# Rework of the instruction ordering where an output projection hands over to the next projection: the tensor-engine order of the first chunk, the issue of the residual adds and splits, and the lead of the pair generator

A Trainium2 kernel in Tile, reviewed for correctness before it was run.

## The reference

~~~python
import jax, jax.numpy as jnp
from jax import lax
import numpy as np
D_MODEL = 2048
BATCH = 1
SEQ = 256
DEPTH = 2
HEAD_DIM = 128
Q_BLOCK = 128
GRID_W = 64
ROPE_THETA = 10000.0
NORM_EPS = 1e-6
NEG_INF = -1e30
A_HEADS = 8
DILATED_BRANCHES = ((128, 1), (512, 4), (2048, 16))
B_Q_HEADS = 8
B_KV_HEADS = 2
B_GROUP = B_Q_HEADS // B_KV_HEADS
C_HEADS = 16
C_Q_RANK = 512
C_KV_RANK = 512
C_NOPE_DIM = 128
C_ROPE_DIM = 64
C_V_DIM = 128
D_FF = 5632
CONV_WIDTH = 3
A_QKV_COLS = 3 * A_HEADS * HEAD_DIM
B_Q_COLS = B_Q_HEADS * HEAD_DIM
B_KV_COLS = B_KV_HEADS * HEAD_DIM
IN0_COLS = A_QKV_COLS + B_Q_COLS + 2 * B_KV_COLS
MIX0_WIDTH = (A_HEADS + B_Q_HEADS) * HEAD_DIM
IN1_COLS = C_Q_RANK + C_KV_RANK + C_ROPE_DIM
MIX1_WIDTH = C_HEADS * C_V_DIM
kernel_name = 'hybrid_dilated_gqa_mla_convglu_encoder'
def rms_norm(x, g):
    xf = x.astype(jnp.float32)
    y = xf * lax.rsqrt(jnp.mean(xf * xf, axis=-1, keepdims=True) + NORM_EPS)
    return (y * g.astype(jnp.float32)).astype(x.dtype)
def rope_cos_sin(pos, dim):
    inv = ROPE_THETA ** (-jnp.arange(0, dim, 2, dtype=jnp.float32) / dim)
    ang = pos.astype(jnp.float32)[:, None] * inv[None, :]
    return jnp.cos(ang), jnp.sin(ang)
def apply_rope(x, cos, sin):
    xf = x.astype(jnp.float32)
    half = x.shape[-1] // 2
    x1, x2 = xf[..., :half], xf[..., half:]
    c = cos[None, :, None, :]
    s = sin[None, :, None, :]
    return jnp.concatenate([x1 * c - x2 * s, x2 * c + x1 * s], axis=-1).astype(x.dtype)
def axial_rope(x, row, col):
    half = x.shape[-1] // 2
    xr = apply_rope(x[..., :half], *rope_cos_sin(row, half))
    xc = apply_rope(x[..., half:], *rope_cos_sin(col, half))
    return jnp.concatenate([xr, xc], axis=-1)
def dense_block_attention(q, k, v, scale):
    bsz, seq, hk, grp, dq = q.shape
    dv = v.shape[-1]
    nb = seq // Q_BLOCK
    qb = jnp.swapaxes(q.reshape(bsz, nb, Q_BLOCK, hk, grp, dq), 0, 1)
    def one_block(qi):
        s = jnp.einsum('bqhgd,bkhd->bhgqk', qi, k, preferred_element_type=jnp.float32) * scale
        p = jax.nn.softmax(s, axis=-1)
        return jnp.einsum('bhgqk,bkhd->bqhgd', p.astype(v.dtype), v)
    out = lax.map(one_block, qb)
    return jnp.swapaxes(out, 0, 1).reshape(bsz, seq, hk * grp * dv)
def dilated_attention(q, k, v, scale):
    bsz, seq, heads, hd = q.shape
    nb = seq // Q_BLOCK
    qb = jnp.swapaxes(q.reshape(bsz, nb, Q_BLOCK, heads, hd), 0, 1)
    starts = jnp.arange(nb, dtype=jnp.int32) * Q_BLOCK
    def one_block(args):
        qi, s0 = args
        qpos = s0 + jnp.arange(Q_BLOCK, dtype=jnp.int32)
        outs, lses = [], []
        for (window, dil) in DILATED_BRANCHES:
            reach = window // (2 * dil)
            offs = dil * jnp.arange(-reach, reach + 1, dtype=jnp.int32)
            kpos = qpos[:, None] + offs[None, :]
            valid = (kpos >= 0) & (kpos < seq)
            idx = jnp.clip(kpos, 0, seq - 1)
            kg = k[:, idx]
            vg = v[:, idx]
            s = jnp.einsum('bqhd,bqjhd->bhqj', qi, kg, preferred_element_type=jnp.float32) * scale
            s = jnp.where(valid[None, None], s, NEG_INF)
            m = jnp.max(s, axis=-1, keepdims=True)
            e = jnp.exp(s - m)
            den = jnp.sum(e, axis=-1)
            o = jnp.einsum('bhqj,bqjhd->bqhd', (e / den[..., None]).astype(vg.dtype), vg,
                           preferred_element_type=jnp.float32)
            outs.append(o)
            lses.append(m[..., 0] + jnp.log(den))
        alpha = jax.nn.softmax(jnp.stack(lses, axis=0), axis=0)
        alpha = jnp.transpose(alpha, (0, 1, 3, 2))[..., None]
        return jnp.sum(alpha * jnp.stack(outs, axis=0), axis=0).astype(q.dtype)
    out = lax.map(one_block, (qb, starts))
    return jnp.swapaxes(out, 0, 1).reshape(bsz, seq, heads, hd)
def mixer_dilated_gqa(h, w_in, q_norm, k_norm, w_out, pos, row, col):
    bsz, seq, _ = h.shape
    proj = h @ w_in
    c1 = A_QKV_COLS
    c2 = c1 + B_Q_COLS
    c3 = c2 + B_KV_COLS
    a_qkv = proj[..., :c1].reshape(bsz, seq, 3, A_HEADS, HEAD_DIM)
    b_q = proj[..., c1:c2].reshape(bsz, seq, B_Q_HEADS, HEAD_DIM)
    b_k = proj[..., c2:c3].reshape(bsz, seq, B_KV_HEADS, HEAD_DIM)
    b_v = proj[..., c3:].reshape(bsz, seq, B_KV_HEADS, HEAD_DIM)
    scale = HEAD_DIM ** -0.5
    cos, sin = rope_cos_sin(pos, HEAD_DIM)
    a_q = apply_rope(a_qkv[:, :, 0], cos, sin)
    a_k = apply_rope(a_qkv[:, :, 1], cos, sin)
    o_a = dilated_attention(a_q, a_k, a_qkv[:, :, 2], scale).reshape(bsz, seq, A_HEADS * HEAD_DIM)
    b_q = axial_rope(rms_norm(b_q, q_norm), row, col)
    b_k = axial_rope(rms_norm(b_k, k_norm), row, col)
    b_q = b_q.reshape(bsz, seq, B_KV_HEADS, B_GROUP, HEAD_DIM)
    o_b = dense_block_attention(b_q, b_k, b_v, scale)
    return jnp.concatenate([o_a, o_b], axis=-1) @ w_out
def mixer_mla(h, w_in, q_a_norm, kv_a_norm, w_uq, w_ukv, w_out, pos):
    bsz, seq, _ = h.shape
    c = h @ w_in
    c_q = c[..., :C_Q_RANK]
    c_kv = c[..., C_Q_RANK:C_Q_RANK + C_KV_RANK]
    k_r = c[..., C_Q_RANK + C_KV_RANK:]
    cos, sin = rope_cos_sin(pos, C_ROPE_DIM)
    q = (rms_norm(c_q, q_a_norm) @ w_uq).reshape(bsz, seq, C_HEADS, C_NOPE_DIM + C_ROPE_DIM)
    q = jnp.concatenate([q[..., :C_NOPE_DIM], apply_rope(q[..., C_NOPE_DIM:], cos, sin)], axis=-1)
    kv = (rms_norm(c_kv, kv_a_norm) @ w_ukv).reshape(bsz, seq, C_HEADS, C_NOPE_DIM + C_V_DIM)
    k_nope, v = kv[..., :C_NOPE_DIM], kv[..., C_NOPE_DIM:]
    k_rope = apply_rope(k_r[:, :, None, :], cos, sin)
    k = jnp.concatenate([k_nope, jnp.broadcast_to(k_rope, (bsz, seq, C_HEADS, C_ROPE_DIM))], axis=-1)
    o = dense_block_attention(q[:, :, :, None, :], k, v, (C_NOPE_DIM + C_ROPE_DIM) ** -0.5)
    return o @ w_out
def depthwise_conv3(h, w, b):
    ch = h.shape[-1]
    y = lax.conv_general_dilated(h, w[:, None, :].astype(h.dtype), window_strides=(1,),
                                 padding=((CONV_WIDTH // 2, CONV_WIDTH // 2),),
                                 dimension_numbers=('NWC', 'WIO', 'NWC'),
                                 feature_group_count=ch)
    return y + b.astype(h.dtype)
def conv_glu(h, w_up, conv_w, conv_b, w_down):
    u = h @ w_up
    gate, val = u[..., :D_FF], u[..., D_FF:]
    gate = depthwise_conv3(gate, conv_w, conv_b)
    return (jax.nn.gelu(gate, approximate=False) * val) @ w_down
def setup_inputs(seed: int = 0) -> dict:
    key = jax.random.key(seed)
    ks = jax.random.split(key, 32)
    f32 = jnp.float32
    def w(k, shape, fan_in):
        return jax.random.normal(k, shape, f32) * fan_in ** -0.5
    def gain(k, n):
        return 1.0 + 0.02 * jax.random.normal(k, (n,), f32)
    return {
        'x': jax.random.normal(ks[0], (BATCH, SEQ, D_MODEL), f32),
        'l0_mix_pre': gain(ks[1], D_MODEL),
        'l0_w_in': w(ks[2], (D_MODEL, IN0_COLS), D_MODEL),
        'l0_q_norm': gain(ks[3], HEAD_DIM),
        'l0_k_norm': gain(ks[4], HEAD_DIM),
        'l0_w_out': w(ks[5], (MIX0_WIDTH, D_MODEL), MIX0_WIDTH),
        'l0_mix_post': gain(ks[6], D_MODEL),
        'l0_ffn_pre': gain(ks[7], D_MODEL),
        'l0_w_up': w(ks[8], (D_MODEL, 2 * D_FF), D_MODEL),
        'l0_conv_w': w(ks[9], (CONV_WIDTH, D_FF), CONV_WIDTH),
        'l0_conv_b': 0.02 * jax.random.normal(ks[10], (D_FF,), f32),
        'l0_w_down': w(ks[11], (D_FF, D_MODEL), D_FF),
        'l0_ffn_post': gain(ks[12], D_MODEL),
        'l1_mix_pre': gain(ks[13], D_MODEL),
        'l1_w_in': w(ks[14], (D_MODEL, IN1_COLS), D_MODEL),
        'l1_q_a_norm': gain(ks[15], C_Q_RANK),
        'l1_kv_a_norm': gain(ks[16], C_KV_RANK),
        'l1_w_uq': w(ks[17], (C_Q_RANK, C_HEADS * (C_NOPE_DIM + C_ROPE_DIM)), C_Q_RANK),
        'l1_w_ukv': w(ks[18], (C_KV_RANK, C_HEADS * (C_NOPE_DIM + C_V_DIM)), C_KV_RANK),
        'l1_w_out': w(ks[19], (MIX1_WIDTH, D_MODEL), MIX1_WIDTH),
        'l1_mix_post': gain(ks[20], D_MODEL),
        'l1_ffn_pre': gain(ks[21], D_MODEL),
        'l1_w_up': w(ks[22], (D_MODEL, 2 * D_FF), D_MODEL),
        'l1_conv_w': w(ks[23], (CONV_WIDTH, D_FF), CONV_WIDTH),
        'l1_conv_b': 0.02 * jax.random.normal(ks[24], (D_FF,), f32),
        'l1_w_down': w(ks[25], (D_FF, D_MODEL), D_FF),
        'l1_ffn_post': gain(ks[26], D_MODEL),
    }
def reference(x,
              l0_mix_pre, l0_w_in, l0_q_norm, l0_k_norm, l0_w_out, l0_mix_post,
              l0_ffn_pre, l0_w_up, l0_conv_w, l0_conv_b, l0_w_down, l0_ffn_post,
              l1_mix_pre, l1_w_in, l1_q_a_norm, l1_kv_a_norm, l1_w_uq, l1_w_ukv, l1_w_out,
              l1_mix_post, l1_ffn_pre, l1_w_up, l1_conv_w, l1_conv_b, l1_w_down, l1_ffn_post):
    bsz, seq, _ = x.shape
    rows = seq // GRID_W
    pos = jnp.arange(seq, dtype=jnp.int32)
    row = jnp.repeat(jnp.arange(rows, dtype=jnp.int32), GRID_W)
    col = jnp.tile(jnp.arange(GRID_W, dtype=jnp.int32), rows)
    layers = (
        dict(mix_pre=l0_mix_pre, mixer=(l0_w_in, l0_q_norm, l0_k_norm, l0_w_out), mix_post=l0_mix_post,
             ffn_pre=l0_ffn_pre, ffn=(l0_w_up, l0_conv_w, l0_conv_b, l0_w_down), ffn_post=l0_ffn_post),
        dict(mix_pre=l1_mix_pre, mixer=(l1_w_in, l1_q_a_norm, l1_kv_a_norm, l1_w_uq, l1_w_ukv, l1_w_out),
             mix_post=l1_mix_post, ffn_pre=l1_ffn_pre, ffn=(l1_w_up, l1_conv_w, l1_conv_b, l1_w_down),
             ffn_post=l1_ffn_post),
    )
    for i in range(DEPTH):
        p = layers[i]
        h = rms_norm(x, p['mix_pre'])
        if i % 2 == 0:
            m = mixer_dilated_gqa(h, *p['mixer'], pos, row, col)
        else:
            m = mixer_mla(h, *p['mixer'], pos)
        x = x + rms_norm(m, p['mix_post'])
        h = rms_norm(x, p['ffn_pre'])
        x = x + rms_norm(conv_glu(h, *p['ffn']), p['ffn_post'])
    return x
_drawn_inputs = setup_inputs
def setup_inputs(seed=0):
    import zlib
    import numpy as np
    out = dict(_drawn_inputs(seed))
    spreads = {}
    factors = {'l0_q_norm': 5.985,
     'l0_k_norm': 5.957,
     'l0_mix_post': 2.918,
     'l0_ffn_pre': 3.306,
     'l0_conv_b': 4.57,
     'l0_ffn_post': 4.868,
     'l1_mix_pre': 4.84,
     'l1_q_a_norm': 8.0,
     'l1_kv_a_norm': 5.088,
     'l1_mix_post': 18.488,
     'l1_ffn_pre': 13.273,
     'l1_conv_b': 19.311,
     'l1_ffn_post': 29.014}
    for name, (base, spread) in spreads.items():
        noise = np.random.default_rng([zlib.crc32(name.encode()), seed]).standard_normal(out[name].shape)
        drawn = base * np.exp(spread * noise) if base else spread * noise
        out[name] = __import__('jax').numpy.asarray(drawn.astype(out[name].dtype))
    for name, factor in factors.items():
        out[name] = (out[name] * factor).astype(out[name].dtype)
    return out
~~~

## The kernel before

This version passed the check below.

Parts that the change does not touch are left out, as marked.

~~~python
from collections import deque
from contextlib import ExitStack
import numpy as np
import concourse.bass as bass
import concourse.tile as tile
from concourse import mybir
F32 = mybir.dt.float32
F32R = mybir.dt.float32r
BF16 = mybir.dt.bfloat16
AF = mybir.ActivationFunctionType
ALU = mybir.AluOpType
AX = mybir.AxisListType
P = 128
T = 256
D = 2048
KD = D // P
DFF = 5632
KF = DFF // P
NFG = DFF // 512
HD = 128
EPS = 1e-6
NEG = -1e30
HOLD = 3
LAGS = 3, 2, 1
G_NAMES = ["l0_mix_pre", "l0_ffn_pre", "l1_mix_pre", "l1_ffn_pre",
           "l0_conv_w", "l0_conv_b", "l1_conv_w", "l1_conv_b"]
G_COLS = [16] * 4 + [3 * KF, KF] * 2
G_AT = {n: sum(G_COLS[:i]) for i, n in enumerate(G_NAMES)}
G_ALL = sum(G_COLS)
class Model:
    def __init__(self, ctx, tc, a, out):
        self.tc, self.nc, self.a, self.out = tc, tc.nc, a, out
        self.soon, self.bg, self.running = [], deque(), []
        self.held = deque()
        self.gate, self.lead, self.led = (), None, 8
        self.second = None
        pool = lambda name, **k: ctx.enter_context(tc.tile_pool(name=name, **k))
# ... lines 38 to 52 left out
    def tick(self, width=4):
        for item in list(self.soon):
            if self.ready(item[1]) and next(item[0], StopIteration) is StopIteration:
                self.soon.remove(item)
        while self.bg and len(self.running) < width and self.ready(self.bg[0][1]):
            self.running.append(self.bg.popleft()[0])
        for g in list(self.running):
            if next(g, StopIteration) is StopIteration:
                self.running.remove(g)
    def finish(self, gen):
        while self.alive(gen):
            self.tick()
    def drain(self):
        while self.soon or self.bg or self.running:
            self.tick()
    def plan(self, chunks):
        self.chunks = list(chunks)
        self.at = 0
        self.made = {}
        self.loaded = {}
    def _load(self, i):
        if i >= len(self.chunks) or i in self.loaded or i < self.at or i in self.made:
            return
        raw = self.wp.tile([P, 1024], F32, tag="raw", name="raw", bufs=4)
        self.nc.sync.dma_start(out=raw, in_=self.chunks[i])
        self.loaded[i] = raw
    def _split(self, i, parts=1):
        if i >= len(self.chunks) or i in self.made:
            return
        self._load(i)
        raw = self.loaded.pop(i)
        hi = self.wp.tile([P, 1024], F32R, tag="whi", name="whi", bufs=3)
        lo = self.wp.tile([P, 1024], F32R, tag="wlo", name="wlo", bufs=3)
        n = 1024 // parts
        with self.behind(self.gate):
            for j in range(parts):
                s = slice(n * j, n * j + n)
                self.nc.scalar.copy(hi[:, s], raw[:, s])
                self.nc.vector.tensor_tensor(out=lo[:, s], in0=raw[:, s], in1=hi[:, s].bitcast(F32),
                                             op=ALU.subtract)
        self.made[i] = (hi, lo)
    def behind(self, instructions):
        stack = ExitStack()
        for ins in instructions:
            stack.enter_context(self.tc.issue_after(ins.ins))
        return stack
    def weights(self, upto=None):
        i = self.at
        if upto is None:
            upto = i + (2 if self.lead else 3)
            self.follow()
        for j in range(i, upto):
            self._split(j)
        for j in range(upto, i + 6):
            self._load(j) if j < upto + 4 else None
        self.at += 1
        return self.made.pop(i)
    def follow(self):
        if self.lead and not next(self.lead, False):
            self.lead, self.gate = None, ()
    def psum(self, tag, dtype=F32):
        return self.ps.tile([P, 512], dtype, tag=tag, name="ps", bufs=4)
    def warm(self, n):
        ps = self.psum("acc")
        for _ in range(n):
            self.tc.keep_in_program_order(
                self.nc.tensor.matmul(ps[:, :T], self.zeros[:, :P], self.zeros, start=True, stop=True))
    def acc(self, n):
        while self.held and sum(k for _, k in self.held) + n > 4:
            self.finish(self.held.popleft()[0])
        return [self.psum("acc") for _ in range(n)]
    def evac(self, gen, n, after=()):
        self.now(gen, after)
        self.held.append((gen, n))
        return gen
    def mm3(self, ps, lh, ll, rh, rl, start, stop):
        mm = self.nc.tensor.matmul
        mm(ps, lh, rh, start=start, stop=False)
        mm(ps, lh, rl, start=False, stop=False)
        mm(ps, ll, rh, start=False, stop=stop)
    def proj_t(self, nk, x, tag):
        mm = self.nc.tensor.matmul
        out = [self.psum(tag) for _ in range(4)]
        for c in range(nk // 2):
            halves = self.by_halves()
            if halves:
                hi, lo = self.weights(self.at + 1)
                both = lambda a: a.rearrange("p (a t) -> p a t", a=2)
                for ts in halves:
                    for i in range(4):
                        for k in range(2):
                            s = slice(k * 512 + i * P, k * 512 + (i + 1) * P)
                            mm(both(out[i])[:, :, ts], hi[:, s], both(x(k))[:, :, ts],
                               start=k == 0 and ts.start == 0, stop=False)
                            mm(out[i][:, ts], lo[:, s], x(k)[:, ts], start=False, stop=False)
                self.tick()
                continue
            hi, lo = self.weights()
            for i in range(4):
                for kk in range(2):
                    k = 2 * c + kk
                    s = slice(kk * 512 + i * P, kk * 512 + (i + 1) * P)
                    mm(out[i], hi[:, s], x(k), start=k == 0, stop=False)
                    mm(out[i][:, :T], lo[:, s], x(k)[:, :T], start=False, stop=k == nk - 1)
            self.tick()
        return out
    def by_halves(self):
        second, self.second = self.second, None
        if second is None:
            return None
        def halves():
            yield slice(0, P)
            second()
            yield slice(P, T)
        return halves()
    def proj_tok(self, nk, x, order=None, before={}, hold=0):
        out = self.acc(2)
        order = order or list(range(nk))
        n = nk // 2
        def chunk(c, t, w):
            ts = slice(t * P, (t + 1) * P)
            for kk in range(2):
                k = 2 * c + kk
                s = slice(kk * 512, (kk + 1) * 512)
                xh, xl = x(order[k])
                self.mm3(out[t], xh[:, ts], xl[:, ts], w[0][:, s], w[1][:, s], k == 0, k == nk - 1)
        for c in range(n - hold):
            if c in before:
                before[c]()
            halves = self.by_halves()
            w = self.weights(self.at + 1 if halves else None)
            for t, _ in enumerate(halves or range(2)):
                chunk(c, t, w)
            self.tick()
        if hold:
            last = self.at + hold
            ws = [self.weights(last) for _ in range(hold)]
            for t in range(2):
                for c in range(n - hold, n):
                    chunk(c, t, ws[c - n + hold])
        return out
    def proj_small(self, x, n, nk):
        ps, = self.acc(1)
        v = ps[:, :2 * n].rearrange("p (t n) -> p t n", t=2)
        hi, lo = self.weights()
        for t in range(2):
            for k in range(nk):
                s = slice(k * n, (k + 1) * n)
                xh, xl = x(k)
                ts = slice(t * P, (t + 1) * P)
                self.mm3(v[:, t, :], xh[:, ts], xl[:, ts], hi[:, s], lo[:, s], k == 0, k == nk - 1)
        self.tick()
        return v
    def proj_pair(self, x):
        ps, = self.acc(1)
        v = ps.rearrange("p (i t) -> p i t", i=2)
        hi, lo = self.weights()
        for i in range(2):
            for k in range(4):
                s = slice(k * 256 + i * P, k * 256 + (i + 1) * P)
                xh, xl = x(k)
                self.mm3(v[:, i, :], hi[:, s], lo[:, s], xh, xl, k == 0, k == 3)
        self.tick()
        return v
    def turn(self, out, x):
        self.tc.keep_in_program_order(self.nc.tensor.transpose(out, x, self.ident_r))
    def turn_whole(self, out, x):
        self.tc.keep_in_program_order(self.nc.tensor.transpose(out, x, self.ident))
    def joined(self, sp, out, ps):
        b = sp.tile([P, T], F32, tag="half", name="half", bufs=2)
        self.nc.scalar.copy(b, ps[:, T:])
        self.nc.vector.tensor_tensor(out=out, in0=ps[:, :T], in1=b, op=ALU.add)
        return out
    def col(self, tag, n=1, bufs=2):
        return self.small.tile([P, n], F32, tag=tag, name=tag, bufs=bufs)
    def heron(self, s, v, r):
        nc = self.nc
        nc.vector.tensor_tensor(out=r, in0=s, in1=s, op=ALU.mult)
        nc.vector.tensor_tensor(out=r, in0=r, in1=v, op=ALU.add)
        nc.vector.reciprocal(out=r, in_=r)
        nc.vector.scalar_tensor_tensor(out=r, in0=s, scalar=2.0, in1=r, op0=ALU.mult, op1=ALU.mult)
    def rstd_over(self, ss, r, n, dim):
        nc = self.nc
        r2, v, s = self.col("r2", 2), self.col("v8", 8), self.col("s8", 8)
        v, s = (a[:, :2 * n].rearrange("p (t n) -> p t n", t=2) for a in (v, s))
        out = self.small.tile([P, 2, n], F32, tag=f"rr{n}", name="rr", bufs=4)
        nc.vector.scalar_tensor_tensor(out=r2, in0=r, scalar=1.0 / dim, in1=r, op0=ALU.mult, op1=ALU.mult)
        for t in range(2):
            nc.vector.tensor_scalar(out=v[:, t, :], in0=ss[:, t, :], scalar1=r2[:, t:t + 1], scalar2=EPS,
                                    op0=ALU.mult, op1=ALU.add)
        nc.scalar.activation(s, v, AF.Sqrt)
        self.heron(s, v, out)
        for t in range(2):
            nc.vector.tensor_scalar(out=out[:, t, :], in0=out[:, t, :], scalar1=r[:, t:t + 1], scalar2=None,
                                    op0=ALU.mult)
        return out
    def square_sums(self, acc, x):
        junk = self.small.tile([P, 512], BF16, tag="junk", name="junk", bufs=1)
        self.nc.scalar.activation(junk[:, :x.shape[-1]], x, AF.Square, accum_out=acc)
    def table(self, f, x):
        self.nc.scalar.activation(self.spare, x, f)
    def pre_norm(self, sp=None):
        nc = self.nc
        yield
        ss = self.small.tile([P, 2, 4], F32, tag="ss", name="ss", bufs=2)
        for c in range(4):
            while self.led <= 2 * c:
                yield
            for t in range(2):
                self.square_sums(ss[:, t, c:c + 1], self.x[c][:, t, :])
            yield
        tot, v, s = self.col("tot", 2), self.col("prev", 2), self.col("pres", 2)
        self.r = self.col("prer", 2)
        nc.vector.tensor_reduce(out=tot, in_=ss, op=ALU.add, axis=AX.X)
        nc.vector.tensor_scalar(out=v, in0=tot, scalar1=1.0 / D, scalar2=EPS, op0=ALU.mult, op1=ALU.add)
        nc.scalar.activation(s, v, AF.Sqrt)
        self.heron(s, v, self.r)
        yield
        if sp is not None:
            pb = self.psum("at")
            for t in range(2):
                nc.tensor.matmul(pb[:, t * P:(t + 1) * P], self.r[:, t:t + 1].broadcast_to([P, P]), self.ident,
                                 start=True, stop=True)
            self.rb = sp.tile([P, T], F32, tag="rb", name="rb", bufs=1)
            nc.vector.tensor_copy(self.rb, pb[:, :T])
    def gain(self, name, i=0):
        c = G_AT[name] + i
        return self.g[:, c:c + 1]
    def split(self, k, src, pre, ts=slice(0, T)):
        nc = self.nc
        c, j = divmod(k, 4)
        if self.xhl[c] is None:
            self.xhl[c] = self.act.tile([P, 4, 2, T], F32R, tag=f"xm{c}", name=f"xhl{c}")
        xh, xl = self.xhl[c][:, j, 0, ts], self.xhl[c][:, j, 1, ts]
        return self.parted_by(xh, xl, src, self.gain(pre, k))
    def x_parts(self):
        x = self.xhl
        return lambda k: (x[k // 4][:, k % 4, 0, :], x[k // 4][:, k % 4, 1, :])
    def out_proj(self, nk, parts, post, pre, order=None, before={}):
        nc = self.nc
        ss = self.small.tile([P, 2, 4], F32, tag="ss", name="ss", bufs=2)
        m, gains = [], []
        def gain_row(c):
            gb = self.small.tile([P, 512], F32, tag="gb", name="gb", bufs=2)
            nc.sync.dma_start(out=gb, in_=self.a["post"][post:post + 1, 512 * c:512 * c + 512].broadcast_to([P, 512]))
            gains.append(gb)
        def scaled(c, t):
            nc.vector.tensor_tensor(out=m[c][:, t, :], in0=ps[t], in1=gains[c], op=ALU.mult)
        gain_row(0)
        for c in range(3):
            gain_row(c + 1)
            ps = self.proj_tok(nk, parts, order, before if c == 0 else {})
            m.append(self.act.tile([P, 2, 512], F32, tag=f"xm{c + 1}", name=f"m{c}"))
            for t in range(2):
                self.square_sums(ss[:, t, c:c + 1], ps[t])
                scaled(c, t)
            if c == 1:
                self.table(AF.Sqrt, ss[:, 0, 1:2])
        part = self.col("part", 2)
        nc.vector.tensor_reduce(out=part, in_=ss[:, :, 0:3], op=ALU.add, axis=AX.X)
        nc.vector.tensor_scalar(out=part, in0=part, scalar1=1.0 / D, scalar2=EPS, op0=ALU.mult, op1=ALU.add)
        ps = self.proj_tok(nk, parts, order, hold=HOLD)
        m.append(self.small.tile([P, 2, 512], F32, tag="m3", name="m3", bufs=1))
        r = []
        def factor(t):
            cols = self.col("post", 4)
            acc, s, v, u = (cols[:, n:n + 1] for n in range(4))
            r.append(self.col("postr"))
            self.square_sums(acc, ps[t])
            nc.scalar.activation(s, acc, AF.Sqrt, scale=1.0 / D, bias=part[:, t:t + 1])
            nc.vector.tensor_scalar(out=v, in0=acc, scalar1=1.0 / D, scalar2=part[:, t:t + 1],
                                    op0=ALU.mult, op1=ALU.add)
            nc.vector.scalar_tensor_tensor(out=u, in0=s, scalar=s, in1=v, op0=ALU.mult, op1=ALU.add)
            nc.vector.reciprocal(out=u, in_=u)
            return nc.vector.tensor_scalar(out=r[t], in0=s, scalar1=2.0, scalar2=u, op0=ALU.mult, op1=ALU.mult)
        def add(c, t, s):
            x = self.x[c][:, t, s]
            return nc.vector.scalar_tensor_tensor(out=x, in0=m[c][:, t, s], scalar=r[t], in1=x,
                                                  op0=ALU.mult, op1=ALU.add)
        full = slice(0, 512)
        factor(0)
        if pre is None:
            scaled(3, 0)
            for t in range(2):
                if t:
                    factor(1)
                    scaled(3, 1)
                for c in range(4):
                    add(c, t, full)
                    nc.sync.dma_start(out=self.out[:, t, 512 * c:512 * c + 512], in_=self.x[c][:, t, :])
            return
        tp = [None] * 8
        def turns(p, t):
            if t == 0:
                tp[p] = self.psum("at").rearrange("p (i t) -> p i t", i=2)
            for i in range(2):
                k = 2 * p + i
                nc.tensor.transpose(tp[p][:, i, t * P:(t + 1) * P],
                                    self.x[k // 4][:, t, (k % 4) * P:(k % 4 + 1) * P], self.ident)
        self.xhl = [None] * 4
        self.led = 0
        def half(t):
            turns(0, t)
            ts = slice(t * P, (t + 1) * P)
            for i in range(2):
                gate = self.split(i, tp[0][:, i, ts], pre, ts)
            return gate
        add(0, 0, full)
        self._split(self.at)
        half(0)
        turns(1, 0)
        add(1, 0, full)
        turns(2, 0)
        turns(3, 0)
        add(2, 0, full)
        factor(1)
        def pair(p):
            c, h = divmod(p, 2)
            if c and h == 0:
                if c == 3:
                    scaled(3, 0)
                    scaled(3, 1)
                    add(c, 0, full)
                add(c, 1, full)
            if p > 3:
                turns(p, 0)
            turns(p, 1)
            for i in range(2):
                self.split(2 * p + i, tp[p][:, i, :], pre)
        def second():
            self.last = add(0, 1, slice(0, 256))
            with self.behind([self.last]):
                self.gate = half(1)
                add(0, 1, slice(256, 512))
            self.led, self.lead = 1, rest()
        def rest():
            for p in range(1, 8):
                with self.behind([self.last]):
                    pair(p)
                self.led = p + 1
                yield True
        self.second = second
    def attend(self, scores, sc, mask, v, v_gen, put, sp):
        nc, use = self.nc, self.use
        while use["p"] >= self.p_bufs:
            yield
        use["p"] += 1
        num = isinstance(sc, float)
        ps = self.psum("at").rearrange("p (i k) -> p i k", i=2)
        for i in range(2):
            pairs = scores(i)
            for n, (l, r) in enumerate(pairs):
                self.tc.keep_in_program_order(
                    nc.tensor.matmul(ps[:, i, :], l, r, start=n == 0, stop=n == len(pairs) - 1))
        nm, den = self.col("nm", 2, 3), self.col("den", 2, 3)
        p = sp.tile([P, 2, T], F32, tag="p", name="p", bufs=self.p_bufs)
        if mask is not None:
            for i in range(2):
                nc.vector.scalar_tensor_tensor(out=p[:, i, :], in0=ps[:, i, :], scalar=sc[:, i:i + 1],
                                               in1=mask[:, i, :], op0=ALU.mult, op1=ALU.add)
            nc.vector.tensor_reduce(out=nm, in_=p, op=ALU.max, axis=AX.X, negate=True)
        else:
            nc.vector.tensor_reduce(out=nm, in_=ps, op=ALU.max, axis=AX.X, negate=True)
            if num:
                nc.vector.tensor_scalar(out=nm, in0=nm, scalar1=sc, scalar2=None, op0=ALU.mult)
            else:
                nc.vector.tensor_tensor(out=nm, in0=nm, in1=sc, op=ALU.mult)
        for i in range(2):
            mul = 1.0 if mask is not None else sc if num else sc[:, i:i + 1]
            nc.scalar.activation(p[:, i, :], (ps if mask is None else p)[:, i, :], AF.Exp, bias=nm[:, i:i + 1],
                                 scale=mul, accum_out=den[:, i:i + 1])
        nc.vector.reciprocal(out=den, in_=den)
        for i in range(2):
            nc.vector.tensor_scalar(out=p[:, i, :], in0=p[:, i, :], scalar1=den[:, i:i + 1], scalar2=None,
                                    op0=ALU.mult)
        for _ in range(LAGS[0]):
            yield
        while use["pT"] >= 2:
            yield
        use["pT"] += 1
        pT = sp.tile([P, 2, 2, T], F32R, tag="pT", name="pT", bufs=2)
        pt = self.psum("at").rearrange("p (j q) -> p j q", j=2)
        for j in range(2):
            for i in range(2):
                self.turn_whole(pt[:, j, i * P:(i + 1) * P], p[:, i, j * P:(j + 1) * P])
        self.parted(pT[:, 0], pT[:, 1], pt)
        use["p"] -= 1
        for _ in range(LAGS[1]):
            yield
        while not v_gen or self.alive(v_gen[0]):
            yield
        po = self.psum("at")[:, :T]
        for j in range(2):
            vh, vl = v(j)
            self.mm3(po, vh, vl, pT[:, 0, j, :], pT[:, 1, j, :], j == 0, j == 1)
        use["pT"] -= 1
        h, l = put
        nc.scalar.copy(h, po)
        nc.vector.tensor_tensor(out=l, in0=po, in1=h.bitcast(F32), op=ALU.subtract)
    def parted(self, hi, lo, x):
        self.nc.scalar.copy(hi, x)
        self.nc.vector.tensor_tensor(out=lo, in0=x, in1=hi.bitcast(F32), op=ALU.subtract)
    def parted_by(self, hi, lo, x, r):
        h = self.nc.scalar.activation(hi, x, AF.Copy, scale=r)
        return h, self.nc.vector.scalar_tensor_tensor(out=lo, in0=x, scalar=r, in1=hi.bitcast(F32),
                                                      op0=ALU.mult, op1=ALU.subtract)
    def mixed(self, sp):
        oh = [sp.tile([P, 4, T], F32R, name=f"oh{i}") for i in range(4)]
        ol = [sp.tile([P, 4, T], F32R, name=f"ol{i}") for i in range(4)]
        return lambda h: (oh[h // 4][:, h % 4, :], ol[h // 4][:, h % 4, :])
    def turned(self, sp, ps, n, block, tab, put, scale=None):
        nc = self.nc
        whole = []
        for t in range(2):
            x = ps[t][:, :n * P]
            y = sp.tile([P, 512], F32, tag="y", name="y", bufs=4)[:, :n * P]
            z = sp.tile([P, 512], F32, tag="z", name="z", bufs=1)[:, :n * P]
# ... lines 470 to 472 left out
            def times(out, a, b):
                if scale is not None and scale.__code__.co_argcount == 1:
                    nc.vector.scalar_tensor_tensor(out=out, in0=a, scalar=scale(t), in1=b,
                                                   op0=ALU.mult, op1=ALU.mult)
# ... lines 477 to 479 left out
            for a in range(2):
                times(blocks(z)[:, :, :, a, :], blocks(x)[:, :, :, 1 - a, :],
                      sin[:, :, :, a, :].broadcast_to([P, n, P // block // 2, block]))
            nc.vector.tensor_tensor(out=y, in0=y, in1=z, op=ALU.add)
            if scale is not None and scale.__code__.co_argcount == 2:
                for i in range(n):
                    s = slice(i * P, (i + 1) * P)
                    nc.vector.tensor_scalar(out=y[:, s], in0=y[:, s], scalar1=scale(t, i), scalar2=None,
                                            op0=ALU.mult)
# ... lines 489 to 501 left out
    def first_x(self, sp):
        xt = []
        def load(p):
            xt.append(sp.tile([P, 2, T], F32, tag=f"k{p % 4}", name="xt", bufs=1))
# ... lines 506 to 521 left out
    def mixer0(self, pre):
        nc, tc, a = self.nc, self.tc, self.a
        with tc.tile_pool(name="mix0", bufs=1) as sp:
            self.first_x(sp)
            self.ident = self.const.tile([P, P], F32, name="ident")
            nc.scalar.dma_start(out=self.ident, in_=a["ident"])
            self.ident_r = self.const.tile([P, P], F32R, name="ident_r")
            x = self.x_parts()
# ... lines 530 to 532 left out
            table = lambda tag, name: sp.tile([P, 2, 2, 1, P], F32, tag=tag, name=name, bufs=1)
            tabA, tabB = [], [table("tab0", "tabB0"), table("tab1", "tabB1")]
            vB = sp.tile([P, 2, 2, 256], F32R, name="vB")
            kB = sp.tile([P, 2, 2, T], F32R, name="kB")
            def first_loads():
                for _ in range(5):
                    yield
                for c in range(4):
                    self.x[c] = self.act.tile([P, 2, 512], F32, name=f"x{c}")
                    nc.sync.dma_start(out=self.x[c], in_=a["x"][c])
                    if c == 1:
                        raw = table("tab2", "tabraw")
                        nc.sync.dma_start(out=raw, in_=a["ropeB"])
                        z = sp.tile([P, 512], F32, tag="z", name="z", bufs=1)
# ... lines 547 to 560 left out
                nc.sync.dma_start(out=tabA[0], in_=a["ropeA"])
                nc.scalar.copy(self.ident_r, self.ident)
            loads = self.now(first_loads())
            norm = self.now(self.pre_norm(), (loads,))
            def head_rstd(ps, n, factor, put):
                ss = self.small.tile([P, 2, n], F32, tag=f"hs{n}", name="hs", bufs=2)
                for t in range(2):
                    for i in range(n):
                        self.square_sums(ss[:, t, i:i + 1], ps[t][:, i * P:(i + 1) * P])
                yield
                rr = self.rstd_over(ss, self.r, n, HD)
                if factor != 1.0:
                    nc.vector.tensor_scalar(out=rr, in0=rr, scalar1=factor, scalar2=None, op0=ALU.mult)
# ... lines 574 to 581 left out
            def q_tiles():
                return [sp.tile([P, 2, T], F32R, tag=f"q{i}", name=f"q{i}", bufs=2) for i in range(4)]
# ... lines 584 to 587 left out
            def scores(q, k):
                def pairs(i):
                    bs = slice(i * P, (i + 1) * P)
                    return [(q[:, 0, bs], k[:, 0, :]), (q[:, 0, bs], k[:, 1, :]), (q[:, 1, bs], k[:, 0, :])]
                return pairs
            def headB(h, q, sc):
                kv = h // 4
                s = slice(kv * P, (kv + 1) * P)
                yield from self.attend(scores(q[h % 4], kB[:, kv]), sc[0][:, :, h % 4], None,
                                       lambda j: (vB[:, 0, j, s], vB[:, 1, j, s]), [kvB], o(8 + h), sp)
            def headA(h, q, k, v, v_gen, sc, mask):
                i = h % 4
                s = slice(i * P, (i + 1) * P)
                yield from self.attend(scores(q[i], k[i]), sc, mask[0], lambda j: (v[0][:, 0, j, s], v[0][:, 1, j, s]),
                                       v_gen, o(h), sp)
# ... lines 603 to 610 left out
            def evac_qA(ps, q, gi):
                if gi == 0:
                    mask.append(sp.tile([P, 2, T], F32, tag="tab1", name="mask", bufs=1))
# ... lines 614 to 617 left out
            def evac_kA(ps, k):
                k += [sp.tile([P, 2, T], F32R, tag=f"k{i}", name=f"k{i}", bufs=1) for i in range(4)]
                yield from self.turned(sp, ps, 4, 64, tabA[0], lambda i: k[i], lambda t: self.r[:, t:t + 1])
            def evac_vA(ps, v):
                v.append(sp.tile([P, 2, 2, 512], F32R, tag="v", name="v", bufs=1))
# ... lines 623 to 634 left out
    def mixer1(self, pre):
        nc, tc, a = self.nc, self.tc, self.a
        with tc.tile_pool(name="mix1", bufs=1) as sp:
# ... lines 638 to 641 left out
            tab = sp.tile([P, 2, 2, 1, 64], F32, name="tabC")
            nc.sync.dma_start(out=tab, in_=a["ropeC"])
            cq = sp.tile([P, 4, 2, T], F32R, name="cq")
            ckv = sp.tile([P, 4, 2, T], F32R, name="ckv")
            kr = sp.tile([P, 2, T], F32R, name="kr")
            nc.vector.memset(kr[64:, 1, :].bitcast(F32), 0.0)
            def latent(ps, row, out):
                g = sp.tile([P, 512], F32, tag="grow", name="grow", bufs=1)
                nc.sync.dma_start(out=g, in_=a["lat"][row:row + 1, :].broadcast_to([P, 512]))
                ss = self.small.tile([P, 2, 1], F32, tag="ls", name="ls", bufs=2)
                for t in range(2):
                    self.square_sums(ss[:, t, :], ps[t])
                rr = self.rstd_over(ss, self.r, 1, 512)
                whole = []
                for t in range(2):
                    y = sp.tile([P, 512], F32, tag="y", name="y", bufs=2)
# ... lines 658 to 667 left out
            def rope(y, z, v, n):
                nc.vector.tensor_tensor(out=y, in0=v, in1=tab[:, :, 0].broadcast_to([P, 2, n, 64]), op=ALU.mult)
                for h in range(2):
                    d, f = slice(32 * h, 32 * h + 32), slice(32 - 32 * h, 64 - 32 * h)
                    nc.vector.tensor_tensor(out=z[:, :, :, d], in0=v[:, :, :, f],
                                            in1=tab[:, :, 1, :, d].broadcast_to([P, 2, n, 32]), op=ALU.mult)
                nc.vector.tensor_tensor(out=y, in0=y, in1=z, op=ALU.add)
            def room(tag, n):
                t = sp.tile([P, 512], F32, tag=tag, name=tag, bufs=2 if tag == "y" else 1)
                return t[:, :2 * n * 64].rearrange("p (t h f) -> p t h f", t=2, f=64)
            def proj_kr():
                ps, = self.acc(1)
                hi, lo = self.weights()
                for k in range(KD):
                    s = slice(k * 64, (k + 1) * 64)
                    xhl = xs[k // 4][:, k % 4].rearrange("p a t -> p (a t)")
                    nc.tensor.matmul(ps[:64], hi[:, s], xhl, start=k == 0, stop=False)
                    nc.tensor.matmul(ps[:64, :T], lo[:, s], xhl[:, :T], start=False, stop=k == KD - 1)
                self.tick()
                return ps
            def evac_kr(ps):
                k, y, z = (room(tag, 1) for tag in ("grow", "y", "z"))
                raw = sp.tile([P, 512], F32, tag="p", name="raw", bufs=self.p_bufs)[:64]
                nc.scalar.copy(raw[:, T:], ps[:64, T:])
                nc.vector.tensor_tensor(out=raw[:, :T], in0=ps[:64, :T], in1=raw[:, T:], op=ALU.add)
                yield
                v = self.psum("at")[:, :2 * 64].rearrange("p (t f) -> p t f", t=2)
                for t in range(2):
                    nc.tensor.transpose(v[:, t, :], raw[:, t * P:(t + 1) * P], self.ident[:64, :64])
                hl = sp.tile([P, 2, 512], F32R, tag="hl", name="hl", bufs=2)
                tok = hl[:, 0, :].rearrange("p (t a b f) -> p t a b f", t=2, a=2, b=2)
# ... lines 699 to 710 left out
            def evac_qr(v, qr):
                v = v.rearrange("p t (h f) -> p t h f", f=64)
                y, z = room("y", 4), room("z", 4)
                tok = sp.tile([P, 2, 512], F32R, tag="hl", name="hl", bufs=2).rearrange(
# ... lines 715 to 718 left out
                qr.append(sp.tile([P, 4, T], F32R, tag="qr", name="qr", bufs=2))
# ... lines 720 to 732 left out
            for p in range(8):
# ... lines 734 to 737 left out
                def evac_qk(w, src, qk=qk, p=p):
                    if not qk:
                        qk.append(self.act.tile([P, 2, 2, 2, T], F32R, tag=f"xm{p % 4}", name="qk"))
                    self.parted(qk[0][:, src, :, 0, :], qk[0][:, src, :, 1, :], w)
                    yield
                def evac_v(w, v=v):
                    v.append(sp.tile([P, 2, 2, 256], F32R, tag="v", name="v", bufs=3))
# ... lines 745 to 750 left out
                def head(h, qk=qk, v=v, qr=qr, v_gen=v_gen):
                    i = h % 2
                    def scores(b):
                        bs = slice(b * P, (b + 1) * P)
                        qt, kt = qk[0][:, 0, i], qk[0][:, 1, i]
                        return [(qt[:, 0, bs], kt[:, 0, :]), (qt[:, 0, bs], kt[:, 1, :]), (qt[:, 1, bs], kt[:, 0, :]),
                                (qr[0][:, h % 4, bs], kr[:, 0, :]), (qr[0][:, h % 4, bs], kr[:, 1, :])]
                    s = slice(i * P, (i + 1) * P)
                    yield from self.attend(scores, scale, None, lambda j: (v[0][:, 0, j, s], v[0][:, 1, j, s]),
                                           v_gen, o(h), sp)
# ... lines 761 to 764 left out
    def ffn(self, layer, pre):
        nc, tc = self.nc, self.tc
        with tc.tile_pool(name=f"ffn{layer}", bufs=1) as sp:
            xs = self.xhl
            x = lambda k: xs[k // 4][:, k % 4].rearrange("p a t -> p (a t)")
            gh = [sp.tile([P, 4, T], F32R, name=f"gh{i}") for i in range(NFG)]
            gl = [sp.tile([P, 4, T], F32R, name=f"gl{i}") for i in range(NFG)]
            cw = lambda j, c: self.gain(f"l{layer}_conv_w", j * KF + c)
            norm = self.now(self.pre_norm(sp))
            for gi in range(NFG):
# ... lines 775 to 777 left out
                for i in range(4):
                    c = 4 * gi + i
                    g = self.joined(sp, sp.tile([P, T], F32, tag="g", name="g", bufs=2), pg[i])
                    y = sp.tile([P, T], F32, tag="yf", name="yf", bufs=4)
                    nc.vector.tensor_tensor(out=g, in0=g, in1=self.rb, op=ALU.mult)
                    nc.scalar.activation(y, g, AF.Identity, scale=cw(1, c), bias=self.gain(f"l{layer}_conv_b", c))
                    nc.vector.scalar_tensor_tensor(out=y[:, 1:], in0=g[:, :T - 1], scalar=cw(0, c), in1=y[:, 1:],
                                                   op0=ALU.mult, op1=ALU.add)
                    nc.vector.scalar_tensor_tensor(out=y[:, :T - 1], in0=g[:, 1:], scalar=cw(2, c),
                                                   in1=y[:, :T - 1], op0=ALU.mult, op1=ALU.add)
                    nc.scalar.activation(y, y, AF.Gelu)
                    act.append(y)
                pv = self.proj_t(KD, x, "at")
                for i in range(4):
                    u = self.joined(sp, sp.tile([P, T], F32, tag="u", name="u", bufs=2), pv[i])
# ... lines 793 to 797 left out
    def run(self):
# ... lines 799 to 801 left out
        self.g = self.const.tile([P, G_ALL], F32, name="gains")
        nc.scalar.dma_start(out=self.g, in_=a["gains"])
        one = self.small.tile([P, 2], F32, name="one", bufs=1)
# ... lines 805 to 807 left out
        self.zeros = self.const.tile([P, T], BF16, name="zeros")
# ... lines 809 to 840 left out
def _consts():
# ... lines 842 to 848 left out
    return {"ropeA": by_token(_rope(pos, HD)), "ropeB": by_token(ropeB), "ropeC": by_token(_rope(pos, 64)),
            "mask": mask.reshape(2, P, T).transpose(1, 0, 2), "ident": np.eye(P, dtype=np.float32)}
def kernel(**inp):
    import concourse.bacc as bacc
# ... lines 853 to 873 left out
    arr = {f"in_{k}": np.ascontiguousarray(v) for k, v in arr.items()}
    nc = bacc.Bacc("TRN2", target_bir_lowering=False, num_devices=1)
    aps = {k[3:]: nc.dram_tensor(k, v.shape, mybir.dt.from_np(v.dtype), kind="ExternalInput").ap()
           for k, v in arr.items()}
    out = nc.dram_tensor("out_x", (2, P, D), F32, kind="ExternalOutput").ap().rearrange("t p f -> p t f")
    with tile.TileContext(nc) as tc, ExitStack() as ctx:
        Model(ctx, tc, aps, out).run()
    res = run_bass_kernel_spmd(nc, [arr], core_ids=[0])
    return np.asarray(res.results[0]["out_x"]).reshape(1, T, D)
~~~

## The change

The change shortens the stretch between the end of one output projection and the start of the next projection. The first chunk's half-by-half matmuls and the first two pairs of transposes are held in program order on the tensor engine, and the generator of later pairs starts one step earlier, inside the second half of that chunk. Residual adds and transposes that are not urgent move into `pair`. The later pairs, the weight splits and the square sums queue behind the split of the second token half, so that this split is issued as early as possible.

~~~diff
--- before.py
+++ after.py
@@ -126,11 +126,11 @@
         self.held.append((gen, n))
         return gen
     def mm3(self, ps, lh, ll, rh, rl, start, stop):
         mm = self.nc.tensor.matmul
-        mm(ps, lh, rh, start=start, stop=False)
-        mm(ps, lh, rl, start=False, stop=False)
-        mm(ps, ll, rh, start=False, stop=stop)
+        return (mm(ps, lh, rh, start=start, stop=False),
+                mm(ps, lh, rl, start=False, stop=False),
+                mm(ps, ll, rh, start=False, stop=stop))
     def proj_t(self, nk, x, tag):
         mm = self.nc.tensor.matmul
         out = [self.psum(tag) for _ in range(4)]
         for c in range(nk // 2):
@@ -141,11 +141,15 @@
                 for ts in halves:
                     for i in range(4):
                         for k in range(2):
                             s = slice(k * 512 + i * P, k * 512 + (i + 1) * P)
-                            mm(both(out[i])[:, :, ts], hi[:, s], both(x(k))[:, :, ts],
-                               start=k == 0 and ts.start == 0, stop=False)
-                            mm(out[i][:, ts], lo[:, s], x(k)[:, ts], start=False, stop=False)
+                            self.tc.keep_in_program_order(
+                                mm(both(out[i])[:, :, ts], hi[:, s], both(x(k))[:, :, ts],
+                                   start=k == 0 and ts.start == 0, stop=False))
+                            self.tc.keep_in_program_order(
+                                mm(out[i][:, ts], lo[:, s], x(k)[:, ts], start=False, stop=False))
+                        if ts.start and i == 0:
+                            self.follow()
                 self.tick()
                 continue
             hi, lo = self.weights()
             for i in range(4):
@@ -168,22 +172,26 @@
     def proj_tok(self, nk, x, order=None, before={}, hold=0):
         out = self.acc(2)
         order = order or list(range(nk))
         n = nk // 2
-        def chunk(c, t, w):
+        def chunk(c, t, w, kept=None):
             ts = slice(t * P, (t + 1) * P)
             for kk in range(2):
                 k = 2 * c + kk
                 s = slice(kk * 512, (kk + 1) * 512)
                 xh, xl = x(order[k])
-                self.mm3(out[t], xh[:, ts], xl[:, ts], w[0][:, s], w[1][:, s], k == 0, k == nk - 1)
+                for ins in self.mm3(out[t], xh[:, ts], xl[:, ts], w[0][:, s], w[1][:, s], k == 0, k == nk - 1):
+                    if kept:
+                        self.tc.keep_in_program_order(ins)
+                if kept and t == 1 and kk == 0:
+                    self.follow()
         for c in range(n - hold):
             if c in before:
                 before[c]()
             halves = self.by_halves()
             w = self.weights(self.at + 1 if halves else None)
             for t, _ in enumerate(halves or range(2)):
-                chunk(c, t, w)
+                chunk(c, t, w, halves)
             self.tick()
         if hold:
             last = self.at + hold
             ws = [self.weights(last) for _ in range(hold)]
@@ -257,10 +265,11 @@
         ss = self.small.tile([P, 2, 4], F32, tag="ss", name="ss", bufs=2)
         for c in range(4):
             while self.led <= 2 * c:
                 yield
-            for t in range(2):
-                self.square_sums(ss[:, t, c:c + 1], self.x[c][:, t, :])
+            with self.behind(self.gate):
+                for t in range(2):
+                    self.square_sums(ss[:, t, c:c + 1], self.x[c][:, t, :])
             yield
         tot, v, s = self.col("tot", 2), self.col("prev", 2), self.col("pres", 2)
         self.r = self.col("prer", 2)
         nc.vector.tensor_reduce(out=tot, in_=ss, op=ALU.add, axis=AX.X)
@@ -346,10 +355,12 @@
             if t == 0:
                 tp[p] = self.psum("at").rearrange("p (i t) -> p i t", i=2)
             for i in range(2):
                 k = 2 * p + i
-                nc.tensor.transpose(tp[p][:, i, t * P:(t + 1) * P],
-                                    self.x[k // 4][:, t, (k % 4) * P:(k % 4 + 1) * P], self.ident)
+                ins = nc.tensor.transpose(tp[p][:, i, t * P:(t + 1) * P],
+                                          self.x[k // 4][:, t, (k % 4) * P:(k % 4 + 1) * P], self.ident)
+                if p < 2:
+                    self.tc.keep_in_program_order(ins)
         self.xhl = [None] * 4
         self.led = 0
         def half(t):
             turns(0, t)
@@ -358,37 +369,35 @@
                 gate = self.split(i, tp[0][:, i, ts], pre, ts)
             return gate
         add(0, 0, full)
         self._split(self.at)
-        half(0)
+        with self.behind(half(0)):
+            add(1, 0, full)
         turns(1, 0)
-        add(1, 0, full)
-        turns(2, 0)
-        turns(3, 0)
-        add(2, 0, full)
         factor(1)
         def pair(p):
             c, h = divmod(p, 2)
             if c and h == 0:
                 if c == 3:
                     scaled(3, 0)
                     scaled(3, 1)
+                if c > 1:
                     add(c, 0, full)
                 add(c, 1, full)
-            if p > 3:
+            if p > 1:
                 turns(p, 0)
             turns(p, 1)
             for i in range(2):
                 self.split(2 * p + i, tp[p][:, i, :], pre)
         def second():
-            self.last = add(0, 1, slice(0, 256))
-            with self.behind([self.last]):
+            last = add(0, 1, slice(0, 256))
+            with self.behind([last]):
                 self.gate = half(1)
                 add(0, 1, slice(256, 512))
             self.led, self.lead = 1, rest()
         def rest():
             for p in range(1, 8):
-                with self.behind([self.last]):
+                with self.behind(self.gate):
                     pair(p)
                 self.led = p + 1
                 yield True
         self.second = second
~~~

## The check

The check is the build for the chip, then a run in the instruction-level simulator with its race detector on. The run must end, and the outputs must be finite and agree with the reference within bounds. The ways it can end:

A. it passes
B. a data race: two accesses to the same memory (SBUF, PSUM or DRAM) that nothing orders, a PSUM bank conflict among them
C. a semaphore race: a wait that different increments can meet, or an increment or clear that is not ordered with a wait and can change what the wait sees
D. deadlock or hang: instructions wait on each other for ever, whether the build finds the cycle, the simulator stops, or the run times out
E. NaN or inf turns up in an output or on the way
F. wrong values: finite, but they differ from the reference by more than the check allows
G. a read of memory that was never written or still holds another tile's data, or an access out of bounds
H. the build refuses the kernel: no space, an operand or instruction that the hardware rules do not allow, or a check of the builder such as low-precision accumulation
I. the chip stops the program with an error

## The review, before the run

**PSUM `acc` slots across the handover (highest risk).** `psum` gives each tag `bufs=4`, and one [P, 512] fp32 tile fills a bank. The Trainium skill's PSUM page lists eight banks, so there is no spare.

- `out_proj` takes two `acc` tiles per column group.
- Groups 0 to 2 release theirs through `square_sums` and `scaled(c, t)`, traced inside the loop.
- Group 3 keeps both of its tiles. When `pre` is set, their last reader is `scaled(3, 0)` / `scaled(3, 1)`, traced only in `pair(6)`.

The next consumer in `ffn` is `proj_t`, which takes four tiles. The call for `pg` is not shown. It must use `acc`, because `pv` uses `"at"` and the transposes `tp` need `"at"` during the `pg` group. When chunk 0 starts, two slots are free. `out[0]` and `out[1]` get them. `out[2]` can be written first only after a `scaled(3, t)` has run.

**What orders `scaled(3, t)` before the change.** `rest` used `self.behind([self.last])`, where `last` is `add(0, 1, slice(0, 256))`. That add needs only `m[0]` and `factor(1)`. The vector engine could therefore reach `scaled(3, t)` while the matmuls for `i=2,3` waited, and the unmarked transposes of `half(1)` could pass those matmuls.

**What orders it after the change.** `rest` now uses `self.behind(self.gate)`, where the gate is the last split of `half(1)`. The edges for `ffn` layer 0 are:

1. `scaled(3, 0)` and `scaled(3, 1)` are vector instructions, so they must issue after the gate's vector half, the `lo` of `split(1)` for tokens 128 to 255.
2. That split reads `tp[0]`, written by `turns(0, 1)`.
3. `turns(0, 1)` has `p < 2`, so it is now kept in program order. `halves()` calls `second()` only after the first half, so it is traced after all 16 first-half matmuls, which are kept too.
4. The kept first-half matmul for `i=2` needs a slot for `out[2]`.
5. That slot comes free only when `scaled(3, 0)` or `scaled(3, 1)` has read group 3's `ps`.

Step 5 returns to step 1. Tracing `pair(6)` one chunk earlier does not help, since the edge is to the gate, not to a chunk. If `keep_in_program_order` is a hard order among marked tensor instructions, no schedule exists and the slot allocation stops at build time. The body of that function is not shown; a soft preference would leave an escape. This is the place that deserves the least trust.

**`mixer1` entry.** `proj_tok` needs two `acc` tiles beside the two held ones, which fits four. The same gate there closes no cycle through `acc`.

**Checked and found safe:**
- Residual adds: each (c, t) is added once. (0,0) and (1,0) are added up front, (0,1) in two halves in `second`, (1,1) in `pair(2)`, and both halves of c=2 and c=3 in `pair(4)` and `pair(6)`.
- Transposes: `p > 1` now covers `turns(2, 0)` and `turns(3, 0)`, so every `tp[p]` is created before `turns(p, 1)`. Fewer `at` slots are held than before.
- Lead count: `follow` inside chunk 0 traces `pair(1)`, and chunk c then traces `pair(c+1)`. Chunk 7 exhausts the generator and clears the gate. Splits precede their matmul readers.
- `xm` tags: `xhl[c+1]` is first written after the adds that read `m[c]`.
- `pre_norm`: the `led <= 2 * c` test still waits for both token halves of `x[c]`. Its gate adds only a scalar-engine edge to an earlier instruction.
- `mm3` now returns a tuple; callers that ignore it are unaffected. `behind(half(0))` receives the (scalar, vector) pair from `parted_by`.
- Accumulation flags, shapes and dtypes are unchanged, so the numerics are the same wherever the program runs.
- Data ordering remains derived from tile accesses. So a race is unlikely.

Chances: A 17%, B 1%, C 1%, D 76%, E 1%, F 2%, G 1%, H 1%, I 0%.

Forecast: D.

## The result

The version deadlocked.

~~~text
DeadlockException: Deadlock detected!
Tile gb_7999 (needed by I-8000, InstDMACopy from kernel.py::306) is waiting for a slot of tag 'gb' (without tag= or offset=, a tile's tag is its name) of pool 'small' (bufs=2); all of that tag's slots are held by gb_2755, gb_7997.
Tile raw_3182 (needed by I-3183, InstDMACopy from kernel.py::77) is waiting for a slot of tag 'raw' (without tag= or offset=, a tile's tag is its name) of pool 'wp' (bufs=4); all of that tag's slots are held by raw_2991, raw_3009, raw_3011, raw_3115.
Tile ps_3113 (needed by I-3125, InstMatmult from kernel.py::146) is waiting for a slot of tag 'acc' of pool 'ps' (bufs=4); all of that tag's slots are held by ps_2913, ps_2914, ps_3111, ps_3112.
If the tiles on a line above must be live at the same time, raise bufs= for their tag or give some of them another tag.
  line 888, in kernel: with tile.TileContext(nc) as tc, ExitStack() as ctx:
~~~

## The repair

A later version passed the same check. Against the failing version:

~~~diff
--- before.py
+++ after.py
@@ -119,23 +119,24 @@
                 self.nc.tensor.matmul(ps[:, :T], self.zeros[:, :P], self.zeros, start=True, stop=True))
     def acc(self, n):
         while self.held and sum(k for _, k in self.held) + n > 4:
             self.finish(self.held.popleft()[0])
         return [self.psum("acc") for _ in range(n)]
     def evac(self, gen, n, after=()):
         self.now(gen, after)
         self.held.append((gen, n))
         return gen
-    def mm3(self, ps, lh, ll, rh, rl, start, stop):
+    def mm3(self, ps, lh, ll, rh, rl, start, stop, kept=False):
         mm = self.nc.tensor.matmul
-        return (mm(ps, lh, rh, start=start, stop=False),
-                mm(ps, lh, rl, start=False, stop=False),
-                mm(ps, ll, rh, start=False, stop=stop))
+        keep = self.tc.keep_in_program_order if kept else lambda ins: None
+        keep(mm(ps, lh, rh, start=start, stop=False))
+        keep(mm(ps, lh, rl, start=False, stop=False))
+        keep(mm(ps, ll, rh, start=False, stop=stop))
     def proj_t(self, nk, x, tag):
         mm = self.nc.tensor.matmul
         out = [self.psum(tag) for _ in range(4)]
         for c in range(nk // 2):
             halves = self.by_halves()
             if halves:
                 hi, lo = self.weights(self.at + 1)
                 both = lambda a: a.rearrange("p (a t) -> p a t", a=2)
                 for ts in halves:
@@ -167,36 +168,34 @@
         def halves():
             yield slice(0, P)
             second()
             yield slice(P, T)
         return halves()
     def proj_tok(self, nk, x, order=None, before={}, hold=0):
         out = self.acc(2)
         order = order or list(range(nk))
         n = nk // 2
-        def chunk(c, t, w, kept=None):
+        def chunk(c, t, w, kept=False):
             ts = slice(t * P, (t + 1) * P)
             for kk in range(2):
                 k = 2 * c + kk
                 s = slice(kk * 512, (kk + 1) * 512)
                 xh, xl = x(order[k])
-                for ins in self.mm3(out[t], xh[:, ts], xl[:, ts], w[0][:, s], w[1][:, s], k == 0, k == nk - 1):
-                    if kept:
-                        self.tc.keep_in_program_order(ins)
+                self.mm3(out[t], xh[:, ts], xl[:, ts], w[0][:, s], w[1][:, s], k == 0, k == nk - 1, kept)
                 if kept and t == 1 and kk == 0:
                     self.follow()
         for c in range(n - hold):
             if c in before:
                 before[c]()
             halves = self.by_halves()
             w = self.weights(self.at + 1 if halves else None)
             for t, _ in enumerate(halves or range(2)):
-                chunk(c, t, w, halves)
+                chunk(c, t, w, bool(halves))
             self.tick()
         if hold:
             last = self.at + hold
             ws = [self.weights(last) for _ in range(hold)]
             for t in range(2):
                 for c in range(n - hold, n):
                     chunk(c, t, ws[c - n + hold])
         return out
     def proj_small(self, x, n, nk):
@@ -366,26 +365,25 @@
             turns(0, t)
             ts = slice(t * P, (t + 1) * P)
             for i in range(2):
                 gate = self.split(i, tp[0][:, i, ts], pre, ts)
             return gate
         add(0, 0, full)
         self._split(self.at)
         with self.behind(half(0)):
             add(1, 0, full)
+        scaled(3, 0)
         turns(1, 0)
+        scaled(3, 1)
         factor(1)
         def pair(p):
             c, h = divmod(p, 2)
             if c and h == 0:
-                if c == 3:
-                    scaled(3, 0)
-                    scaled(3, 1)
                 if c > 1:
                     add(c, 0, full)
                 add(c, 1, full)
             if p > 1:
                 turns(p, 0)
             turns(p, 1)
             for i in range(2):
                 self.split(2 * p + i, tp[p][:, i, :], pre)
         def second():
~~~

## Which parts matter

Each of these was run through the same check:

- the repair without its part at lines 176 to 176 (from `def chunk(c, t, w, kept=None):`) of the failing version: passed the check
- the repair without its part at lines 193 to 193 (from `chunk(c, t, w, halves)`) of the failing version: passed the check
- only the part of the repair at lines 380 to 382 (from `if c == 3:`) of the failing version: was refused by the build ("  line 885, in kernel: with tile.TileContext(nc) as tc, ExitStack() as ctx:")
- the repair without its part at lines 375 to 376 (from `turns(1, 0)`) of the failing version: was refused by the build ("  line 884, in kernel: with tile.TileContext(nc) as tc, ExitStack() as ctx:")
- only the part of the repair at lines 176 to 176 (from `def chunk(c, t, w, kept=None):`) of the failing version: deadlocked, as before
- only the part of the repair at lines 193 to 193 (from `chunk(c, t, w, halves)`) of the failing version: deadlocked, as before

## Why

The fault is a cycle through two of the four PSUM `acc` slots. It closes at the hand-over from an output projection, called with `pre` set, to the `ffn` gate projection.

**Holders, in code order**

1. Column group 3 of `out_proj` takes two `acc` tiles in `ps = self.proj_tok(nk, parts, order, hold=HOLD)`. The numbers fit `ps_2913` and `ps_2914`.
2. Their last readers are `scaled(3, 0)` and `scaled(3, 1)`. In the failing version these are traced only in `pair(6)`, where `c == 3` and `h == 0`.
3. `proj_t` then makes four tiles, fitting `ps_3111` to `ps_3114`. Each `i` issues four matmuls in the first half. Counting from I-3117, `i=0` and `i=1` use eight, so I-3125 is the first matmul of `i=2`, which writes `ps_3113`. The tool places I-3125 at line 146, the first of the two kept matmuls there. All four slots are taken by then.
4. `second()` runs after the whole first half has been traced. It traces `half(1)`, whose transposes `turns(0, 1)` have `p < 2` and are now kept in program order behind that matmul. The last split that reads them, a scalar and a vector instruction, becomes `self.gate`.
5. `pair(1)` is traced in chunk 0 and `pair(c + 1)` in chunk c, so `pair(6)` falls in chunk 5, inside `with self.behind(self.gate):`.

So I-3125 waits for `scaled(3, 0)` or `scaled(3, 1)`, which come later in code. Those wait for the gate split. The split waits for `turns(0, 1)`, and those transposes wait behind I-3125.

Before the change, `pair` stood behind `self.last`, an add that needs no kept transpose. Neither these matmuls nor these transposes were marked to keep program order, so no such ring existed.

**The other two lines of the message follow from this**

- `gb_2755` fits the gain row of group 3, which `scaled(3, t)` reads; it was never released. `gb_7999` belongs to a later `gain_row`.
- The four `raw` tiles wait for `_split`, which also stands behind `self.gate`; `raw_3182` is a later load.

**The repair**

Two parts work together. `scaled(3, 0)` and `scaled(3, 1)` are added around `turns(1, 0)` in `out_proj`, and the same calls are deleted from `pair`. The last readers of both group-3 tiles are then traced before chunk 0 and outside any `behind`. Nothing they need depends on the second half. This cures the cycle: the release no longer depends on the waiter, and the kept order and the gate both remain.

- With the insertion left out but the deletion kept, the build refused the kernel. The deletion alone was also refused. In both, no `scaled(3, t)` is left on the path with `pre` set, so there `m[3]` is never written. Only the traceback line is shown for these refusals, so their exact complaint is unknown.
- The insertion alone was not run. The readers left in `pair(6)` should still hold the slots behind the gate.

The parts at lines 176 and 193 read as unrelated tidying. The repair passed without its part at line 176, and without its part at line 193; each of them alone still deadlocked. A generator as `kept` is already truthy. The `mm3` rewrite was not run apart; it marks the same matmuls as kept, but each one right after it is made instead of after all three, and `proj_t` does not call it.

**Not settled**

The body of `keep_in_program_order` is not shown. No run restores `self.last` alone or removes the keeping alone. That both are needed for the cycle is read from the code.

## On a chip

No program reaches the chip, because the slot allocator finds the cycle at build time; that rests on the tool message. The shortage behind it is real: the Trainium skill's PSUM page gives eight banks, and four `acc` plus four `at` slots of one bank each use them all, so raising `bufs` for `acc` is not a way out as the pool stands.

## The review in hindsight

The review forecast D and named a cycle that fits the waiting slots in the tool's message, which does not print the ordering edges. The deciding step was counting slots: two `acc` tiles still held by group 3 plus four wanted by `proj_t`, so `out[2]` can be written only after a `scaled(3, t)`. It then followed the new gate back through the kept `turns(0, 1)` to the same matmul. The message confirms the count, with `ps_3113` waiting on `ps_2913`, `ps_2914`, `ps_3111` and `ps_3112`. It also confirms the inference that the unshown call for `pg` uses `acc`.

The one reservation, whether `keep_in_program_order` is a hard order, was fair, since its body is left out. The review did not follow the other holders behind the same gate, the `gb` row and the `raw` tiles, which appear in the message as consequences. That does not affect the forecast.

## What to carry to other kernels

When a change adds program-order or issue-after edges, list each tile still held at that point and find its last reader. If that reader now stands behind an instruction that is itself ordered after a later request for the same tag that no other slot can meet, the slots form a cycle even though no data dependency changed. Count slots at the first instruction that needs one more than are free, and trace the last reader of the old tile before that instruction and outside the new edge, as the passing repair does.
